# A change to a kernel

A Trainium2 kernel in Tile. Each change is traced through the code before it is run; then its result is given, and at the end why.

## The inputs

From the reference program:

~~~python
D_MODEL = 1024
BATCH = 1
SEQ = 512
DEPTH = 1
DEC_BATCH = 8
DEC_SEQ = 4
PAST_LEN = 4096
PAGE_SIZE = 128
N_RET_HEADS = 4
RET_HEAD_DIM = 256
D_RET = N_RET_HEADS * RET_HEAD_DIM
CHUNK = 128
D_CONV = D_MODEL
CONV_WIDTH = 31
N_MEM = 256
N_XA_HEADS = 4
XA_HEAD_DIM = 256
D_XA = N_XA_HEADS * XA_HEAD_DIM
N_BRANCH = 3
D_FF = 4 * D_MODEL
ROPE_BASE = 10000.0
EPS = 1e-6
D_IN = 4 * D_RET + 2 * D_CONV + D_XA + N_BRANCH * D_MODEL
SPLITS = (D_RET, 2 * D_RET, 3 * D_RET, 4 * D_RET, 4 * D_RET + 2 * D_CONV, 4 * D_RET + 2 * D_CONV + D_XA)
kernel_name = "gated_retention_conformer_memory_decoder_step"
_first_inputs = setup_inputs
_narrow_inputs = setup_inputs
~~~

The reference program's inputs, by name, type and shape:

~~~text
x_prompt: float32 [1, 512, 1024]
x_sample: float32 [8, 4, 1024]
mem_prompt: float32 [1, 256, 1024]
state_ret: float32 [1, 8, 4, 256, 256]
state_conv: float32 [1, 8, 30, 1024]
cache_mem_k: float32 [1, 8, 256, 4, 256]
cache_mem_v: float32 [1, 8, 256, 4, 256]
g_mix: float32 [1, 1024]
w_in: float32 [1, 1024, 10240]
ret_gn_g: float32 [1, 1024]
conv_w: float32 [1, 31, 1024]
conv_b: float32 [1, 1024]
conv_ln_g: float32 [1, 1024]
conv_ln_b: float32 [1, 1024]
w_conv_out: float32 [1, 1024, 1024]
w_out: float32 [1, 1024, 1024]
g_ffn: float32 [1, 1024]
w_up: float32 [1, 1024, 4096]
w_down: float32 [1, 4096, 1024]
g_mem: float32 [1, 1024]
w_mem_kv: float32 [1, 1024, 2048]
g_final: float32 [1024]
~~~

## The kernel

This version passes the check below. Parts that the changes do not touch are left out, as marked.

~~~python
from contextlib import ExitStack
import numpy as np
import concourse.bacc as bacc
import concourse.bass as bass
import concourse.tile as tile
from concourse import mybir
from concourse.bass_utils import run_bass_kernel_spmd
from concourse.masks import make_identity
F32 = mybir.dt.float32
F32R = mybir.dt.float32r
AF = mybir.ActivationFunctionType
ALU = mybir.AluOpType
# ... lines 13 to 57 left out
class Builder:
    def __init__(self, ctx, tc, a, o):
# ... lines 60 to 67 left out
        self.later = []
# ... lines 69 to 111 left out
    def run(self, jobs, end=None):
        def lazy(j):
            g = j()
            if g is not None:
                yield from g
        gens = [lazy(j) for j in jobs]
        while gens:
            for g in list(gens):
                try:
                    next(g)
                except StopIteration:
                    gens.remove(g)
            if len(gens) == 1 and end is not None and self.taps and self.dve_ns < end and self.quota > 0:
                self.tap()
    def mm3(self, out, wh, wl, xh, xl, start, stop):
        mm = self.nc.tensor.matmul
        mm(out, wh, xh, start=start, stop=False)
        mm(out, wh, xl, start=False, stop=False)
        mm(out, wl, xh, start=False, stop=stop)
    def vec(self, n, j):
        return self.vecs[:, VEC[n] + j: VEC[n] + j + 1]
    def post(self, t, fn, ns=0, banks=1):
        self.posts.setdefault(t, []).append((fn, ns, banks))
    @staticmethod
    def two(ap):
        return ap.rearrange("p (a b) -> p a b", a=2)
    def load(self, t):
        if t >= len(self.chunks) or "parts" in self.chunks[t] or "products" in self.chunks[t]:
            return
        w, idx = self.chunks[t]["w"]
        ks = self.chunks[t]["ks"]
        if w == "w_mv":
            src = self.a[w][(idx - 8) // 4][:, 2 * (idx % 4):2 * (idx % 4) + 2].rearrange("p s (k c) -> p s k c", k=4)
        else:
            src = self.a[w][idx].rearrange("p (s k) c -> p s k c", s=2)
        if self.second:
            self.loaded[t] = []
            for k in ks:
                raw = self.mx.tile([P, 4, P], F32, name=self.name("raw"), tag="rawh", bufs=4)
                self.nc.sync.dma_start(out=raw, in_=src[:, k])
                self.loaded[t].append(raw)
            return
        if w == "w_out":
            if idx == 0:
                self.wraw = self.big("wraw", [P, 4, 2, 4, P])
            raw = self.wraw[:, idx]
        elif w in ("w_mem_kv", "w_mv") and idx % 6 > 1:
            if idx % 2 == 0:
                self.pair = self.mx.tile([P, 2, 2, 4, P], F32, name=self.name("raws"), tag="S8", bufs=2)
            raw = self.pair[:, idx % 2]
        else:
            raw = self.mx.tile([P, 2, 4, P], F32, name=self.name("raw"), tag="raw", bufs=2)
        self.nc.sync.dma_start(out=raw[:, :len(ks)], in_=src[:, ks[0]:ks[-1] + 1])
        self.loaded[t] = [raw[:, i] for i in range(len(ks))]
    def prep(self, t):
        if t >= len(self.chunks) or t not in self.loaded:
            return
        parts = []
        raws = self.loaded.pop(t)
        for raw in raws:
            hi = self.sb.tile([P, 4, P], F32R, name=self.name("whi"), tag="whi", bufs=4)
            lo = self.sb.tile([P, 4, P], F32R, name=self.name("wlo"), tag="wlo", bufs=4)
            self.nc.scalar.copy(hi, raw)
            parts.append((hi, lo))
        self.chunks[t]["parts"] = lambda: parts
        for raw, (hi, lo) in zip(raws, parts):
            yield
            self.tt(lo, raw, hi, ALU.subtract)
    def pe_cost(self, t):
        c = self.chunks[t]
        return len(c["hs"]) * len(c["ks"]) * 12 * (115 if c["n"] > 256 else 109)
    def up_rhs(self, h, k, s):
        return self.hs[k % 4][:, h, 2 * (k // 4) + s]
    def group_rhs(self, g):
        a = self.ag[g]
        return lambda h, k, s: a[:, h, k, s * HALF:(s + 1) * HALF]
    def pair_step(self, t):
        c = self.chunks[t]
        mm = self.nc.tensor.matmul
# ... lines 191 to 196 stand in the diff
                    mm(out, w[:, i], xs[i][:, h, SLOT[n]], start=(start and i == 0 and w is wh and h == 0),
                       stop=(i == 3 and w is wl), skip_group_check=True)
        s12, s3 = self.tmp("s12"), self.tmp("s3", HALF)
        s1, s2 = s12[:, :HALF], s12[:, HALF:]
        put = c["put"]
        product("m1", p, True)
        self.nc.scalar.copy(s1, p)
        self.units(1)
        product("m6", q, True)
        self.tt(s2, q, s1, ALU.add)
        self.units(1)
        product("m5", r, True)
        self.units(1)
        self.run([lambda: self.prep(t + 2), lambda: self.prep(t + 3)])
        self.load_to(t + 6)
        self.units(1)
        product("m7", q, False)
        self.tt(s3, q, s1, ALU.add)
        put(3, r, s3)
        self.units(1)
        product("m2", p, False)
        put(0, p, None)
        self.units(1)
        product("m4", q, False)
        put(2, q, s1)
        low = c["evac"](1)
        self.units(1)
        product("m3", r, False)
        put(1, r, s2)
        low()
        self.later.append(c["evac"](0))
        self.run([f() for f, _, _ in self.posts.pop(t, [])])
        self.pe_ns += 10500
        self.dve_ns = max(self.dve_ns, self.pe_ns)
    def load_to(self, t):
        while self.loads <= t:
            self.load(self.loads)
            self.loads += 1
    def units(self, n):
        for _ in range(n):
            next(self.wgen, None)
    def quarter(self, u, i):
        if u < 16:
            t = self.mx.tile([P, 4, P], F32, name=self.name("rq"), tag="rq%d" % i, bufs=1)
            src = self.a["w_up"][2 * u + i // 2].rearrange("p (s k) c -> p s k c", s=2)[:, i % 2]
        else:
            t = self.mx.tile([P, 4, P], F32, name=self.name("rq"), tag="rq%d" % (i % 4), bufs=1)
            src = self.a["w_last"][i % 4, i // 4]
        self.nc.sync.dma_start(out=t, in_=src)
        self.rq[(u, i)] = t
    def high(self, src):
        hi = self.mx.tile([P, 4, P], F32R, name=self.name("sh"), tag="sh", bufs=8)
        lo = self.mx.tile([P, 4, P], F32R, name=self.name("sl"), tag="sl", bufs=8)
        self.nc.scalar.copy(hi, src)
        return src, hi, lo
    def low(self, s):
        src, hi, lo = s
# ... lines 254 to 260 stand in the diff
            m1 = self.high(a11)
            self.tt(s3, a11, a21, ALU.subtract)
            yield
            self.tt(s2, a22, s3, ALU.subtract)
            yield
            m6 = self.high(s2)
            w["m1"] = self.low(m1)
            self.quarter(u + 1, 0)
            yield
            self.tt(a21, a21, a22, ALU.add)
            yield
            m5 = self.high(a21)
            w["m6"] = self.low(m6)
            yield
            m7 = self.high(s3)
            w["m5"] = self.low(m5)
            self.quarter(u + 1, 2)
            yield
            m2 = self.high(a12)
            w["m7"] = self.low(m7)
            yield
            m4 = self.high(a22)
            w["m2"] = self.low(m2)
            yield
            self.tt(a12, a12, s2, ALU.subtract)
            yield
            m3 = self.high(a12)
            w["m4"] = self.low(m4)
            self.quarter(u + 1, 3)
            yield
            w["m3"] = self.low(m3)
            self.quarter(u + 1, 1)
            yield
        held = []
        for h, x in ((0, None), (2, None), (None, 0), (3, None), (None, 1), (1, None), (None, 2), (None, 3),
                     (4, None), (5, None), (6, None), (7, None)):
            if h is None:
                self.scale_back(x)()
            else:
                held.append((h, self.high(self.rq[(16, h)])))
                if len(held) > 1:
                    self.residue(*held.pop(0))
            yield
        self.residue(*held.pop(0))
        yield
    def residue(self, i, r):
        self.res[i] = self.low(r)
        if i < 4:
            self.quarter(16, 4 + i)
    def step(self, t):
        c = self.chunks[t]
        if "products" in c:
            return self.pair_step(t)
        self.quota = c.get("quota", 99)
        pt = self.mv_step(t) if "mv" in c else c["last"]() if "last" in c else self.dense(c)
        self.pe_ns += self.pe_cost(t)
        self.dve_ns = max(self.dve_ns, self.pe_ns)
        self.after(t, c, pt)
    def dense(self, c):
        mm = self.nc.tensor.matmul
        pt = self.ps.tile([P, 2, 512], F32, name=self.name("pp"), tag="pp", bufs=2)
        parts = c["parts"]()
        n, nk = c["n"], 4 * len(c["ks"])
        x = c["rhs"]()
        if isinstance(x, tuple):
            x = lambda h, k, s, x=x: x[h][:, k, s * n:(s + 1) * n]
        for k in range(nk):
            w = [parts[k // 4][i][:, k % 4] for i in range(2)]
            for i, h in ((0, 0), (0, 1), (1, 0)):
                for s in c["hs"]:
                    mm(pt[:, s, :n], w[i], x(h, k, s), start=(k == 0 and i == h),
                       stop=(k == nk - 1 and i == 1))
        return pt
    def after(self, t, c, pt):
# ... lines 335 to 340 left out
        self.run([lambda: self.prep(t + 2)])
        if c.get("ffn"):
            self.load_to(t + 6)
        self.units(c.get("units", 0))
        later, self.later = self.later, []
        self.run(later)
        jobs = [lambda: c["evac"](pt)]
        if c.get("late"):
            self.run([f() for f, _, _ in posts])
            posts = []
        tails, banks = [], 0
        for f, _, nb in posts:
            if banks + nb > 4:
                self.run(jobs + tails, end)
# ... lines 355 to 359 left out
        if sum(ns for _, ns, _ in posts) > 1500:
            self.run(jobs, end)
            self.run(tails, end)
        else:
            self.run(jobs + tails, end)
# ... lines 365 to 367 left out
        while self.taps and self.dve_ns < end and self.quota > 0:
            self.tap()
    def flush(self, c):
        while self.taps and self.taps[0][0] <= c:
            self.taps.pop(0)[1]()
    def evac_mem(self, j):
        def f(pt):
            t = self.tmp("mkv", NM)
            self.nc.scalar.copy(t, pt[:, 0, :NM])
            self.post(self.index[("mem", j)] + 5, lambda: self.mk_scale(j, t))
# ... lines 378 to 706 left out
    def ret_scores(self, h):
# ... lines 708 to 714 left out
        def tail():
            self.sc = self.big("sc", [P, 2, SC_W], F32R)
            for pair in ((0, 1), (2, 3)):
                ts = []
                for jb in pair:
# ... lines 720 to 816 left out
    def ret_upd(self, h, w, gs):
        b = {g: self.bank("up") for g in gs}
# ... lines 819 to 847 left out
    def ln_mean(self):
        self.flush(49)
        b = self.mean_of(self.ysum)
        def tail():
            mean = self.tmp("mean")
            for s in range(2):
                self.nc.scalar.copy(mean[:, s * HALF:(s + 1) * HALF], b[s][:, :HALF])
            self.vsum = self.mx.tile([P, T], F32, name="vsum", tag="ysum")
            sqs = {}
            def sub(c):
                self.tt(self.y[:, c], self.y[:, c], mean, ALU.subtract)
                sqs[c] = self.vsum if c == 0 else self.tmp("sq")
                self.act(sqs[c], self.y[:, c], AF.Square)
            def add(c):
                self.tt(self.vsum, self.vsum, sqs[c], ALU.add)
            self.pipeline(50, NC8, [(0, sub), (2, lambda c: add(c) if c else None)])
        return tail
    def ln_var(self):
        self.flush(50)
        b = self.mean_of(self.vsum)
        def tail():
            r = self.tmp("lnr")
            for s in range(2):
                self.act(r[:, s * HALF:(s + 1) * HALF], b[s][:, :HALF], AF.Sqrt, bias=self.epsc)
            self.v("reciprocal", r, r)
            self.yh = self.big("yh", [P, NC8, T], F32R)
            self.yl = self.big("yl", [P, NC8, T], F32R)
            zs = {}
            def scale(c):
                self.stt(self.y[:, c], self.y[:, c], self.vec("ln_g", c), r, ALU.mult, ALU.mult)
                zs[c] = self.tmp("zs")
                self.act(zs[c], self.y[:, c], AF.Sigmoid, bias=self.vec("ln_b", c))
            def silu(c):
                z = self.y[:, c]
                self.stt(z, z, self.vec("ln_b", c), zs[c], ALU.add, ALU.mult)
                self.nc.scalar.copy(self.yh[:, c], z)
            def low(c):
                self.tt(self.yl[:, c], self.y[:, c], self.yh[:, c], ALU.subtract)
            self.pipeline(51, NC8, [(0, scale), (1, silu), (2, low)])
        return tail
    def conv_rhs(self):
        self.flush(51)
        return self.yh, self.yl
    def evac_conv_out(self, j):
        def f(pt):
            if j == 0:
                self.mh = self.big("mh", [P, NC8, T], F32R)
                self.ml = self.big("ml", [P, NC8, T], F32R)
            t = self.tmp("co")
            self.tt(self.two(t), pt[:, :, :HALF], self.two(self.g1[:, j]), ALU.mult)
            self.tt(t, t, self.m[:, j], ALU.add)
            yield from self.split(self.mh[:, j], self.ml[:, j], t)
        return f
    def evac_out(self, j):
        def f(pt):
            i, par = j // 2, j % 2
            if j == 0:
                self.x1 = self.big("x1", [P, NC8, T])
                self.ssq = self.mx.tile([P, T], F32, name="ssq", tag="ssq")
            if par == 0:
                self.hs.append(self.big("hs", [P, 2, 8, HALF], F32R))
                self.z = self.mx.tile([P, 4, HALF], F32, name=self.name("z"), tag="Z", bufs=2)
            h = self.hs[i][:, :, 2 * par:2 * par + 2]
            x = self.two(self.x1[:, j])
            self.tt(x, pt[:, :, :HALF], self.two(self.xin[j]), ALU.add)
            gf = self.vec("g_ffn", j)
            self.act(h[:, 0], x, AF.Copy, scale=gf)
            sq = self.ssq if j == 0 else self.tmp("sq")
            self.act(sq, self.x1[:, j], AF.Square)
            self.act(self.z[:, 2 * par:2 * par + 2], x, AF.Copy, scale=gf)
            yield
            self.stt(h[:, 1], x, gf, h[:, 0], ALU.mult, ALU.subtract)
# ... lines 920 to 926 stand in the diff
            self.tt(z[:, 1], z[:, 0], z[:, 1], ALU.subtract)
            self.tt(z[:, 0], z[:, 2], z[:, 0], ALU.subtract)
            self.tt(z[:, 2], z[:, 2], z[:, 1], ALU.subtract)
            self.tt(z[:, 3], z[:, 3], z[:, 2], ALU.subtract)
            yield
            yield from self.split(self.hs[i][:, 0, 4:], self.hs[i][:, 1, 4:], z)
        return tail
    def ffn_scale(self):
        b = self.mean_of(self.ssq)
        def tail():
            self.v2 = self.tmp("v2")
            for s in range(2):
                self.act(self.v2[:, s * HALF:(s + 1) * HALF], b[s][:, :HALF], AF.Identity, bias=self.epsc)
            self.rs2 = self.mx.tile([P, T], F32, name="rs2", tag="rs2")
            self.nc.scalar.copy(self.rs2, self.v2)
            self.act(self.mx.tile([P, 1], F32, name="warm", tag="warm"), self.epsc, AF.Sqrt)
        return tail
    def scale_x(self, j):
        def tail():
            self.tt(self.x1[:, j], self.x1[:, j], self.v2, ALU.mult)
        return tail
    def invert(self, i):
        def tail():
            r = self.rs2[:, 68 * i:68 * i + 68]
            self.v("reciprocal", r, r)
        return tail
    def act_tile(self, g):
        if g not in self.ag:
            self.ag[g] = self.big("a", [P, 2, 4, T], F32R)
        return self.ag[g]
    def evac_up(self, k):
        def f(pt):
            a = self.act_tile(0)
            r = self.tmp("r")
            self.act(self.two(r), pt[:, :, :HALF], AF.Relu)
            self.act(r, r, AF.Square)
            yield from self.split(a[:, 0, k], a[:, 1, k], r)
        return f
    def put_pair(self, u):
        def put(i, src, add):
            if i == 3:
                self.z = self.mx.tile([P, 4, HALF], F32, name=self.name("z"), tag="Z", bufs=2)
            d = self.z[:, ORDER[i]]
            if add is None:
                self.act(d, src, AF.Relu)
            else:
                self.tt(d, src, add, ALU.add)
        return put
    def evac_pair(self, u):
        def f(par):
            z, a = self.z[:, 2 * par:2 * par + 2], self.act_tile(u // 2)
            k = 2 * (u % 2) + par
            self.act(z if par else z[:, 0], z if par else z[:, 0], AF.Relu)
            self.act(z, z, AF.Square)
            def high():
                self.nc.scalar.copy(self.two(a[:, 0, k]), z)
            def low():
                self.tt(self.two(a[:, 1, k]), z, self.two(a[:, 0, k]), ALU.subtract)
            def scaled():
                self.tt(z, z, self.two(self.rs2), ALU.mult)
                high()
                self.later.append(low)
            if u > 13:
                return scaled
            high()
            return low
        return f
    def scale_back(self, j):
        def tail():
            self.tt(self.x1[:, j], self.x1[:, j], self.rs2, ALU.mult)
        return tail
    def evac_down(self, g, j):
        def f(pt):
            x = self.two(self.x1[:, j])
            self.tt(x, pt[:, :, :HALF], x, ALU.add)
        return f
    def last_step(self, j):
        pt = self.ps.tile([P, 2, 512], F32, name=self.name("pp"), tag="pp", bufs=2)
        a = self.ag[7]
        for k in range(4):
            wh, wl = [w[:, j % 4] for w in self.res[4 * (j // 4) + k]]
            self.mm3(pt[:, 0, :FIRST], wh, wl, a[:, 0, k, :FIRST], a[:, 1, k, :FIRST], k == 0, k == 3)
        return pt
    def evac_last(self, j):
        def f(pt):
            x = self.x1[:, j, :FIRST]
            if j > 1:
                self.tt(self.fsq, self.fsq, self.fsq7, ALU.add)
            self.tt(x, pt[:, 0, :FIRST], x, ALU.add)
            sq = self.tmp("sq", FIRST) if j else self.mx.tile([P, FIRST], F32, name="fsq", tag="ssq")
            self.act(sq, x, AF.Square)
            if j == 0:
                self.fsq = sq
            self.fsq7 = sq
        return f
    def residual(self, b):
        banks = [self.bank("xr") for _ in range(2)]
        for r in range(2):
            o = FIRST + r * P
            for j in range(4):
                self.nc.tensor.transpose(banks[r][:, j * P:(j + 1) * P], self.x1[:, 4 * b + j, o:o + P], self.ident)
        def tail():
            if b == 0:
                self.xr = self.big("xr", [P, 2, D])
                self.yr = self.big("yr", [P, 2, D])
                self.gf = self.big("gf", [P, D])
                self.nc.sync.dma_start(out=self.gf, in_=self.a["g_row"])
                self.acc = self.mx.tile([P, 8], F32, name="acc", tag="warm")
            for r in range(2):
                self.nc.scalar.copy(self.xr[:, r, 512 * b:512 * b + 512], banks[r])
        return tail
    def tok_step(self, r, b):
        pt = self.bank("tok")
        a, o = self.ag[7], FIRST + r * P
        for k in range(4):
# ... lines 1042 to 1048 stand in the diff
        def f(pt):
            sl = slice(512 * b, 512 * b + 512)
            x, y, g = self.xr[:, r, sl], self.yr[:, r, sl], self.gf[:, sl]
            acc = self.acc[:, 4 * r:4 * r + 4]
            if r == b == 0:
                self.fin()
            self.tt(x, pt, x, ALU.add)
            self.act(self.tmp("sqd", 512), x, AF.Square, accum_out=acc[:, b:b + 1])
            if b == 0:
                self.tt(y, x, g, ALU.mult)
                yield
                self.v("tensor_scalar", acc[:, 2:3], acc[:, 0:1], 1.0 / D, EPS, op0=ALU.mult, op1=ALU.add)
                return
            self.act(acc[:, 3:4], acc[:, 1:2], AF.Sqrt, scale=1.0 / D, bias=acc[:, 2:3])
            if r:
                for j in range(5, 7):
                    self.item(j)
            yield
            yield
            self.v("reciprocal", acc[:, 3:4], acc[:, 3:4])
            self.act(self.yr[:, r, :512], self.yr[:, r, :512], AF.Copy, scale=acc[:, 3:4])
            self.stt(y, x, acc[:, 3:4], g, ALU.mult, ALU.mult)
            self.nc.scalar.dma_start(out=self.o["yr"][r][:, :512], in_=self.yr[:, r, :512])
            self.nc.sync.dma_start(out=self.o["yr"][r][:, 512:], in_=y)
            if r:
                self.item(7)
        return f
    def final(self):
        b = self.bank("fin")
        self.nc.tensor.matmul(b[:, :FIRST], self.ones, self.fsq, start=True, stop=False)
        self.nc.tensor.matmul(b[:, :FIRST], self.ones, self.fsq7, start=False, stop=True)
        def tail():
            self.fr = self.tmp("fr", FIRST)
            self.act(self.fr, b[:, :FIRST], AF.Sqrt, bias=self.epsc)
            self.v("reciprocal", self.fr, self.fr)
        return tail
    def item(self, j):
        x = self.x1[:, j, :FIRST]
        self.stt(x, x, self.vec("g_final", j), self.fr, ALU.mult, ALU.mult)
        if j % 2:
            self.nc.sync.dma_start(out=self.o["y"][:, j - 1:j + 1], in_=self.x1[:, j - 1:j + 1, :FIRST])
    def outs(self, js):
        def tail():
            for j in js:
                self.item(j)
                yield
        return tail
    def store(self, dst, src):
        self.post_now_store.append((dst, src))
    def cur(self, key):
        return self.index[key]
    def build(self):
        nc = self.nc
        self.post_now_store = []
        self.s8, self.vf, self.w = {}, {}, {}
        self.vecs = self.const("vecs", [P, NVEC])
        nc.scalar.dma_start(out=self.vecs[:, :64], in_=self.a["vecs"][:, :64])
        memt = [self.mx.tile([P, 2, NM], F32, name=self.name("memt"), tag="memt", bufs=4) for _ in range(4)]
        base = [("mem", j) for j in range(8)] + [("mv", b, i) for b in range(2) for i in range(4)]
        mix = [("qx", 0, 0), ("qx", 0, 1), ("qx", 1, 0), ("qx", 1, 1), ("qx", 2, 0), ("qx", 2, 1), ("g2", 0), ("g2", 1),
               ("qx", 3, 0), ("qx", 3, 1)] + [("g2", j) for j in range(2, 8)]
        for h in range(NH):
            for n in ("k", "q", "v"):
                mix += [(n, h, 0), (n, h, 1)]
            for c in range(2):
                mix += [("g", h, c), ("g0", h, c)]
        seq = list(base)
        glu = 0
        for i, k in enumerate(mix):
            while glu < 8 and GLU_AT[glu] == i:
                seq += [("a", glu), ("gt", glu)]
# ... lines 1120 to 1126 stand in the diff
        self.index = {k: i for i, k in enumerate(seq)}
        ix = self.index
        hx = lambda: (self.hh, self.hl)
        self.chunks = []
        for k in seq:
            n = k[0]
            d = dict(ahead=4, hs=(0, 1), ks=(0, 1), n=HALF, rhs=hx)
            if n == "mem":
                d.update(w=("w_mem_kv", k[1]), ahead=6, hs=(0,), n=NM, rhs=lambda: (self.memh, self.meml),
                         evac=self.evac_mem(k[1]))
            elif n == "mv":
                d.update(w=("w_mv", 8 + 4 * k[1] + k[2]), ahead=6, hs=(0,), n=NM, mv=k[1:], evac=self.evac_mv(*k[1:]))
            elif n == "qx":
                d.update(w=("w_in", 48 + 2 * k[1] + k[2]), evac=self.evac_qx(k[1], k[2]))
            elif n == "g2":
                d.update(w=("w_in", 72 + k[1]), evac=self.evac_gate2(k[1]))
            elif n == "a":
                d.update(w=("w_in", 32 + k[1]), evac=self.evac_a(k[1]))
            elif n == "gt":
                d.update(w=("w_in", 40 + k[1]), evac=self.evac_gt(k[1]))
            elif n in ("k", "q"):
                d.update(w=("w_in", (8 if n == "k" else 0) + 2 * k[1] + k[2]), evac=self.evac_rope(n, k[1], k[2]))
            elif n == "v":
                d.update(w=("w_in", 16 + 2 * k[1] + k[2]), evac=self.evac_v(k[1], k[2]))
            elif n == "g":
                d.update(w=("w_in", 24 + 2 * k[1] + k[2]), evac=self.evac_g(k[2]))
            elif n == "g0":
                d.update(w=("w_in", 56 + 2 * k[1] + k[2]), evac=self.evac_gate0(k[2]))
            elif n == "g1":
                d.update(w=("w_in", 64 + k[1]), evac=self.evac_gate1(k[1]))
            elif n == "co":
                d.update(w=("w_conv_out", k[1]), rhs=self.conv_rhs, evac=self.evac_conv_out(k[1]))
            elif n == "wo":
                d.update(w=("w_out", k[1]), rhs=lambda: (self.mh, self.ml), evac=self.evac_out(k[1]),
# ... lines 1161 to 1174 stand in the diff
                d.update(ks=(1,), last=lambda r=k[1], b=k[2]: self.tok_step(r, b), parts=None,
                         evac=self.evac_tok(k[1], k[2]))
            if n in ("up", "pair", "dn", "last", "tok"):
                d.update(ffn=True, ahead=4 if n == "up" else 0)
            self.chunks.append(d)
        first = [self.mx.tile([P, 4, P], F32, name=self.name("raw"), tag="raw0", bufs=2) for _ in range(2)]
        w0 = self.a["w_mem_kv"][0].rearrange("p (s k) c -> p s k c", s=2)
        for s in range(4):
            nc.sync.dma_start(out=memt[s], in_=self.a["memT"][:, 2 * s:2 * s + 2])
            if s < 2:
                nc.sync.dma_start(out=first[s], in_=w0[:, s])
        self.loaded[0] = first
        self.load(1)
        self.cc = self.const("cc", [P, NCC])
        nc.scalar.dma_start(out=self.cc, in_=self.a["cc"])
        nc.scalar.dma_start(out=self.vecs[:, 64:], in_=self.a["vecs"][:, 64:])
        xt = self.big("xt", [P, 4, D])
        xs = self.mx.tile([TS, D], F32, name="xs", tag="P5")
        def x_load(i):
            if i < 4:
                nc.sync.dma_start(out=xt[:, i], in_=self.a["xp"][i * P:(i + 1) * P])
            else:
                nc.sync.dma_start(out=xs, in_=self.a["xs"])
        self.epsc = self.const("epsc", [P, 1])
        nc.vector.memset(self.epsc, EPS)
        self.ident = self.const("ident", [P, P])
        make_identity(nc, self.ident)
        self.ones = self.const("ones", [P, P])
        nc.vector.memset(self.ones, 1.0 / D)
        self.qsp = self.const("qsp", [P, 2, 2, P])
        self.vst = self.const("vst", [P, 256], F32R)
        self.pm = self.mx.tile([P, 2, 2, P], F32, name="pm", tag="pk")
        self.qall = self.const("qall", [P, 2, P])
        for t in (self.qsp, self.pm, self.qall):
            nc.gpsimd.memset(t, 0.0)
        rstd = self.mx.tile([P, 7], F32, name="rstd", tag="rstd")
        nc.vector.memset(rstd, 1.0)
        dump = self.tmp("dump", 1)
        self.act(dump, self.epsc, AF.Sqrt)
        def square(x, i):
            p = x.shape[0]
            self.act(self.mx.tile([P, D], F32, name=self.name("sqd"), tag="ext", bufs=2)[:p], x, AF.Square,
                     accum_out=rstd[:p, i:i + 1])
        def normalise(xs, i):
            r = rstd[:, i:i + len(xs)]
            self.act(r, r, AF.Sqrt, scale=1.0 / D, bias=self.epsc)
            yield
            self.v("reciprocal", r, r)
            for n, x in enumerate(xs):
                yield
                if n:
                    self.v("tensor_scalar", x, x, r[:x.shape[0], n:n + 1], None, op0=ALU.mult)
                else:
                    self.act(x, x, AF.Copy, scale=r[:, n:n + 1])
        memhl = self.big("memhl", [P, 2, NC8, NM], F32R)
        self.memh, self.meml = memhl[:, 0], memhl[:, 1]
        mb = self.bank("warm")
        for _ in range(WARM):
            nc.tensor.matmul(mb[:, :P], self.ones, self.ones, start=True, stop=True)
        def mem_split(k):
            gm, src = self.vec("g_mem", k), memt[k // 2][:, k % 2]
            self.act(self.memh[:, k], src, AF.Copy, scale=gm)
            yield
            self.stt(self.meml[:, k], src, gm, self.memh[:, k], ALU.mult, ALU.subtract)
        def weight(i):
            hi = self.sb.tile([P, 4, P], F32R, name=self.name("whi"), tag="whi", bufs=4)
            lo = self.sb.tile([P, 4, P], F32R, name=self.name("wlo"), tag="wlo", bufs=4)
            parts0.append((hi, lo))
            yield from self.split(hi, lo, first[i])
        def mem_square(i):
            def tail():
                sq = self.msq
# ... lines 1247 to 1257 left out
        for i in range(2):
            self.run([lambda: weight(i)] + [lambda k=k: mem_split(k) for k in range(4 * i, 4 * i + 4)])
        self.loaded.pop(0)
        self.chunks[0]["parts"] = lambda: parts0
        self.run([lambda: self.prep(1)])
        for i in range(2):
            self.post(1 + i, lambda i=i: mem_square(i))
        self.post(4, self.mem_rms, 900)
# ... lines 1266 to 1279 left out
                gm = self.vec("g_mix", k)
                self.act(self.hh[:, k, :SEQ], b, AF.Copy, scale=gm)
                yield
                self.stt(self.hl[:, k, :SEQ], b, gm, self.hh[:, k, :SEQ], ALU.mult, ALU.subtract)
            return tail
        def xs_transpose():
            b = self.bank("xst")
            for k in range(NC8):
                nc.tensor.transpose(b[:, k * TS:(k + 1) * TS], xs[:, k * P:(k + 1) * P], self.ident[:TS, :TS])
            def tail():
                g = self.vecs[:, VEC["g_mix"]:VEC["g_mix"] + 8].unsqueeze(2).to_broadcast([P, NC8, TS])
                t = self.tmp("xsg", NC8 * TS).rearrange("p (k t) -> p k t", k=NC8)
                self.tt(t, b[:, :NC8 * TS].rearrange("p (k t) -> p k t", k=NC8), g, ALU.mult)
                yield from self.split(self.hh[:, :, SEQ:], self.hl[:, :, SEQ:], t)
            return tail
        for i in range(5):
            self.post((0, 1, 3, 4, 5)[i], lambda i=i: (lambda: x_load(i)))
            self.post((3, 4, 5, 6, 7)[i], lambda i=i: (lambda: x_square(i)))
        self.post(5, lambda: (lambda: normalise([xt[:, 0], xt[:, 1]], 2)))
        self.post(8, lambda: (lambda: normalise([xt[:, 2], xt[:, 3], xs], 4)))
        for k in range(NC8):
            self.post((10, 11, 12, 12, 13, 13, 14, 15)[k], lambda k=k: x_transpose(k), 450)
        self.post(10, xs_transpose, 250)
        def consts():
            def tail():
                self.m = self.big("m", [P, NC8, T])
                self.y = self.big("y", [P, NC8, T])
                for w in range(2):
                    self.load_s8(self.a["cmk"][0, w], ("k", w))
                self.cs = self.const("cossin", [P, 2, T])
                nc.sync.dma_start(out=self.cs, in_=self.a["cs"])
            return tail
        self.post(ix[("mv", 1, 3)], consts)
        def at(key, d, fn, *args):
            self.post(ix[key] + d, lambda: fn(*args), *PE_NS.get(fn.__name__, (0, 0)))
        for h in range(NH):
            at(("qx", h, 1), 1, self.xa1, h)
            at(("qx", h, 1), 3, self.xa2, h)
            at(("qx", h, 1), 4, self.xa3, h)
            at(("qx", h, 1), 5, self.xa4, h)
            assert ix[("g2", 2 * h)] > ix[("qx", h, 1)] + 5
            if h < 3:
                assert ix[("qx", h + 1, 1)] + 1 > ix[("qx", h, 1)] + 4
        def dec_load(h):
            def tail():
                self.dec = self.mx.tile([P, SEQ + P + TS], F32, name=self.name("dec"), tag="dec")
                nc.sync.dma_start(out=self.dec, in_=self.a["dec"][h])
            return tail
        for h in range(NH):
            at(("k", h, 0), 0, dec_load, h)
            at(("k", h, 1), 3, self.ret_k, h)
            at(("q", h, 1), 2, self.ret_scores, h)
            at(("v", h, 1), 1, self.ret_intra_s, h)
            at(("v", h, 1), 2, self.ret_v, h)
            at(("v", h, 1), 3, self.ret_o, h)
            at(("g0", h, 1), 0, self.ret_state, h)
            at(("g0", h, 1), 1, self.ret_back, h)
            for i in range(4):
                k, d = (("g0", h, 1), (2, 3, 4, 4)[i]) if h < 3 else (("co", 0), UPD3 + i)
                at(k, d, self.ret_upd, h, i // 2, (2 * (i % 2), 2 * (i % 2) + 1))
            if h < 3:
                for w in range(2):
                    at(("g0", h, 1), 5 + 2 * w, self.load_s8, self.a["st"][h + 1, w], ("s", w))
        at(("g", 3, 0), 0, self.ln_mean)
        at(("g1", 1), 0, self.ln_var)
        for b in range(2):
            at(("last", 3 + 2 * b), 0, self.residual, b)
        at(("tok", 0, 1), 0, lambda: self.outs(range(3)))
        at(("tok", 1, 0), 0, lambda: self.outs(range(3, 5)))
        self.xin = {}
        def xin_load(j):
            def tail():
# ... lines 1352 to 1365 stand in the diff
            at(("dn", 3, i), 0, self.invert, i)
            if i > 3:
                at(("dn", 6, 4 + i // 2), 0, self.scale_back, i)
        pending = []
        for t in range(len(self.chunks)):
            if t == ix[("wo", 0)]:
                self.second_phase()
                for j in range(2):
                    xin_load(j)()
            self.step(t)
            for dst, src in pending:
                nc.sync.dma_start(out=dst, in_=src)
            pending = self.post_now_store
            self.post_now_store = []
        self.flush(99)
        self.phase.__exit__(None, None, None)
def _constants():
    f = np.float32
    inv = np.power(10000.0, -np.arange(0, 256, 2, dtype=f).astype(np.float64) / 256).astype(f)
    pos = np.concatenate([np.arange(SEQ), np.tile(4096 + np.arange(NS), NB)]).astype(f)
    ang = (pos[None, :] * inv[:, None]).astype(np.float64)
    cs = np.stack([np.cos(ang), np.sin(ang)], axis=1).astype(f)
    gam = 1.0 - np.exp2(-5.0 - np.arange(NH, dtype=np.float64))
    j = np.arange(P)
    diff = np.arange(SEQ)[None, :] - j[:, None]
    dec = np.where(diff >= 0, gam[:, None, None] ** np.maximum(diff, 0)[None], 0.0) * SCALE
    s = np.arange(P)
    ok, b, i = (s % 32) < 8, 2 * (s // 32) + (s % 32) // 4, s % 4
    b2, part = s // 16, (s % 16) // 4
    same = (part < 2)[:, None] & ok[None, :] & (b2[:, None] == b[None, :]) & (i[:, None] <= i[None, :])
    msk = np.where(same[None], gam[:, None, None] ** (-(i[None, :, None] + 1.0)), 0.0) * SCALE
    kds = gam[:, None, None] ** (3.0 - np.tile(np.arange(NS), NB)[None, None, :]) * SCALE + np.zeros((1, P, 1))
    cc = np.zeros((P, NCC))
    for h in range(NH):
        for blk in range(4):
            cc[:, C_KDEC + 4 * h + blk] = gam[h] ** (511 - (P * blk + j)) * SCALE
        cc[:, C_GQ + h] = gam[h] ** (i + 1.0)
        for w in range(2):
            cc[:, C_PAR + w] = (b2 % 2 == w) & (part < 3)
        cc[:, C_G4 + h] = gam[h] ** 4
    return cs, np.concatenate([dec, msk, kds], axis=2).astype(f), cc.astype(f)
def _tiles(w):
    k, n = w.shape
    return w.reshape(k // D, NC8, P, n // P, P).transpose(0, 3, 2, 1, 4).reshape(-1, P, NC8, P)
def _rows(x):
    return x.reshape(x.shape[0], NC8, P).transpose(2, 1, 0)
def kernel(**inputs):
    f = {k: np.asarray(v) for k, v in inputs.items()}
    cs, dec, cc = _constants()
    xs = np.concatenate([f["x_prompt"][0], f["x_sample"].reshape(TS, D)], axis=0)
    cols = [f[n].reshape(NC8, P).T for n in
            ("g_mix", "ret_gn_g", "conv_b", "conv_ln_g", "conv_ln_b", "g_ffn", "g_mem", "g_final")]
    cols.append(f["conv_w"][0].reshape(CW, NC8, P).transpose(2, 1, 0).reshape(P, NC8 * CW))
    sconv = np.zeros((P, NC8, NB, XS), np.float32)
    sconv[:, :, :, :EXT] = f["state_conv"][0].reshape(NB, EXT, NC8, P).transpose(3, 2, 0, 1)
    ck = f["cache_mem_k"][0].reshape(4, 2, NM, NH, 2, P).transpose(3, 1, 5, 0, 4, 2)
    cv = f["cache_mem_v"][0].reshape(4, 2, 2, P, NH, 256).transpose(4, 1, 3, 0, 2, 5)
    st = f["state_ret"][0].reshape(4, 2, NH, 2, P, 256).transpose(2, 1, 4, 0, 3, 5)
    ins = {
        "xT": _rows(xs), "xp": f["x_prompt"][0], "xs": f["x_sample"].reshape(TS, D), "memT": _rows(f["mem_prompt"][0]),
        "vecs": np.concatenate(cols, axis=1),
        "cs": cs, "dec": dec, "cc": cc,
        "sconv": sconv.reshape(P, NC8, NB * XS), "cmk": ck, "cmv": cv, "st": st,
        "w_mem_kv": _tiles(f["w_mem_kv"][0][:, :D]),
        "w_mv": f["w_mem_kv"][0][:, D:].reshape(NC8, P, 2, 512).transpose(2, 1, 0, 3), "w_in": _tiles(f["w_in"][0]),
        "w_conv_out": _tiles(f["w_conv_out"][0]), "w_out": _tiles(f["w_out"][0]),
        "w_up": _tiles(f["w_up"][0])[:, :, [0, 2, 4, 6, 1, 3, 5, 7]], "w_down": _tiles(f["w_down"][0]),
        "w_last": f["w_down"][0][-512:].reshape(4, P, 2, 4, P).transpose(0, 2, 1, 3, 4),
        "g_row": np.broadcast_to(f["g_final"], (P, D)),
    }
    ins = {k: np.ascontiguousarray(v) for k, v in ins.items()}
    outs = {"y": (P, NC8, FIRST), "yr": (2, P, D), "mkv": (8, P, NM), "mv": (2, 2, P, 512), "stp": (NH, P, 512), "sts": (NH, 2, P, 4, 2, 256),
# ... lines 1438 to 1458 left out
~~~

## The check

Each version is built for the chip and then run in the instruction-level simulator with its race detector on. The run must end, and the outputs must be finite and agree with the reference within bounds. A version can fail by a data race, a semaphore race, a deadlock, NaN or inf, wrong values, a read of memory that it has not written, or a refusal by the build. The simulator fills memory that was never written with NaN and refuses most reads of bytes that still belong to an earlier tile. Tile gives a tile its slot at its first write; tiles of one tag take their slots in the order in which the code first writes them, while other ready work may be reordered; a deadlock over slots is found when the kernel is built.

## Change 1, to the kernel above

~~~diff
--- before.py
+++ after.py
@@ -191,6 +191,8 @@
         p, q, r = [self.bank(n)[:, :HALF] for n in "pqr"]
         wts, xs = c["products"](), c["slots"]()
         def product(n, out, start):
+            while n not in wts:
+                self.units(1)
             wh, wl = wts[n]
             for i in range(4):
                 for w, h in ((wh, 0), (wh, 1), (wl, 0)):
@@ -254,7 +256,7 @@
         self.tt(lo, src, hi, ALU.subtract)
         return hi, lo
     def weights(self):
-        for u in range(2, 16):
+        for u in range(1, 16):
             a11, a12, a21, a22 = [self.rq[(u, i)] for i in range(4)]
             s3, s2 = [self.mx.tile([P, 4, P], F32, name=self.name("s"), tag="ss", bufs=2) for _ in range(2)]
             w = self.wp[u] = {}
@@ -920,7 +922,7 @@
             if j:
                 self.tt(self.ssq, self.ssq, sq, ALU.add)
             if par:
-                self.post(self.index[("wo", j + 1) if j < 7 else ("up", 1)], lambda z=self.z: self.sums(i, z))
+                self.post(self.index[("wo", j + 1) if j < 7 else ("up", 0)], lambda z=self.z: self.sums(i, z))
         return f
     def sums(self, i, z):
         def tail():
@@ -1042,7 +1044,7 @@
             wh, wl = [self.wide(w) for w in self.res[4 * b + k]]
             xh, xl = [a[:, h, k, o:o + P] for h in range(2)]
             self.mm3(pt, xh, xl, wh, wl, k == 0, k == 3)
-            if r == b == 0 and k == 1:
+            if r == b == 0 and k == 2:
                 self.fin = self.final()
         return pt
     def evac_tok(self, r, b):
@@ -1120,7 +1122,7 @@
                 glu += 1
             seq.append(k)
         seq += [("g1", j) for j in range(8)] + [("co", j) for j in range(8)] + [("wo", j) for j in range(8)]
-        seq += [("up", k) for k in range(4)]
+        seq += [("up", 0), ("up", 1), ("pair", 1)]
         for u in range(2, 16):
             seq += [("pair", u)] + [("dn", u // 2 - 1, 4 * (u % 2) + j) for j in range(4)]
         seq += [("last", j) for j in range(8)] + [("tok", r, b) for r in range(2) for b in range(2)]
@@ -1161,14 +1163,14 @@
                          units=k[1] // 6)
             elif n == "up":
                 d.update(w=("w_up", k[1]), late=k[1] == 0, rhs=lambda: self.up_rhs, evac=self.evac_up(k[1]),
-                         units=2 + k[1] // 2)
+                         units=3 + k[1])
             elif n == "pair":
                 d.update(products=lambda u=k[1]: self.wp.pop(u), slots=lambda: self.hs, put=self.put_pair(k[1]),
                          evac=self.evac_pair(k[1]))
             elif n == "dn":
                 g = k[1]
                 d.update(w=("w_down", 8 * (g // 2) + k[2]), ks=(g % 2,), rhs=lambda g=g: self.group_rhs(g),
-                         evac=self.evac_down(g, k[2]), units=1 + (g == 6 and k[2] > 3))
+                         evac=self.evac_down(g, k[2]), units=1 + (g == 6 and k[2] > 3) + (g < 7 and k[2] == 7))
             elif n == "last":
                 d.update(ks=(1,), hs=(0,), last=lambda j=k[1]: self.last_step(j), parts=None, evac=self.evac_last(k[1]))
             else:
@@ -1352,14 +1354,14 @@
                 self.xin[j] = self.tmp("xin")
                 nc.sync.dma_start(out=self.xin[j], in_=self.a["xT"][:, j])
             return tail
-        self.loads = ix[("pair", 2)]
+        self.loads = ix[("pair", 1)]
         self.hs, self.ag, self.rq, self.wp, self.res = [], {}, {}, {}, {}
         self.wgen = self.weights()
         for j in range(2, 8):
             at(("wo", j), -2, xin_load, j)
         at(("wo", 7), 1, self.ffn_scale)
         for i in range(4):
-            at(("wo", 2 + i), 0, lambda i=i: (lambda: self.quarter(2, (0, 2, 3, 1)[i])))
+            at(("wo", 2 + i), 0, lambda i=i: (lambda: self.quarter(1, (0, 2, 3, 1)[i])))
         for j in range(8):
             at(("pair", 2) if j < 2 else ("dn", 0, j - 2) if j < 6 else ("pair", 3), 0, self.scale_x, j)
         for i in range(8):
~~~

### Trace

1. The hunks, in order.
 - `product` gains `while n not in wts: self.units(1)`, touching the weight generator.
 - `weights` starts at `u = 1`, touching `rq0..3`, `ss`, `sh`, `sl`.
 - The last `sums` post moves from `("up", 1)` to `("up", 0)`, touching the `Z` tile and `hs[3]`.
 - `final()` is issued at `k == 2`, touching bank `fin`.
 - The sequence becomes `up 0, up 1, pair 1, pair 2, dn(0,0..3), pair 3, ...`.
 - Units become `3 + k[1]` for `up`, plus one for each `dn` with `k[2] == 7`.
 - `self.loads` starts at `ix[("pair", 1)]`, and the first quarters are those of `u = 1`.

2. Can the `while` loop spin for ever, or miss a product? One `u` of `weights` has 11 yields. `m1` appears at step 3, `m6` at 5, `m5` at 6, `m7` at 7, `m2` at 8, `m4` at 10, `m3` at 11. Units before `pair 1`: `wo` 6 and 7 give 2, `up 0` gives 3, `up 1` gives 4, total 9. `pair 1` adds 7, giving 16, which is step 5 of `u = 2`. The units inside `pair 2` precede each later product by 1, 2, 4, 5, 6 and 7, so a start at step 4 would suffice. `wp.pop(2)` finds its dict, made at unit 12, and the generator still fills that same dict. `pair 3` starts at 27, again step 5. The loop body never runs there, and later starts are only further ahead.

3. Does the generator finish before `last`? It has 15 × 11 + 13 = 178 steps. Units: 9 + 7 + 14 × 11 + 4 + 7 = 181. Before `pair 15` the count is 165, exactly the end of `u = 15`. `scale_back(0)` is step 168, inside `pair 15`, after the evacuation of `dn(6,0)`; `scale_back(3)` is step 173, after that of `dn(6,3)`. Step 178 falls in `dn(6,6)`, so all eight `res` entries exist for `last_step`.

4. Do the 8 slots of `sh` and `sl` run out? A pair never starts with its generator beyond step 11 of its own `u`. Before `pair 15` seven tiles are live; `high(rq[(16,0)])` takes the eighth after `m1` is issued, and the next comes after product `m6`, when `m1` has its last reader in the code already. No wait on later work results.

5. Do the quarters arrive in code order? `quarter(1, (0,2,3,1)[i])` is posted at `wo` 2 to 5, and the first `next` of the generator is in `wo 6`. The sources are `w_up[2]` and `w_up[3]`, the two tiles that `up 2` and `up 3` used. Closed.

6. Is `hs[3][:, :, 4:]` written before `pair 1` reads it through `SLOT`? `evac_out(7)` runs in `after` of `wo 7` and posts to `up 0`, whose posts run with `late`. That is two chunks before `pair 1`. Closed by `self.run([f() for f, _, _ in posts])`.

7. Do loads and preps still meet? With `up 0` numbered 0, `load_to(6)` fetches `dn(0,0..2)` and `up 1` fetches `dn(0,3)`: four `rawh` tiles for 4 slots. `pair 1` preps chunks 4 and 5. `pair 2` asks for 5, gone from `loaded`, and preps 6 before loading `dn(0,4)`. What `ahead` does stands in left-out lines; no failure follows from the printed ones.

8. Who writes group 0 of the activations before `dn(0,0)` reads it? `evac_up(0)` and `evac_up(1)` write `a[:, 0, k]` and `a[:, 1, k]` for k = 0, 1. `evac_pair(1)` uses `act_tile(1 // 2)`, tile 0, with `k = 2 * (u % 2) + par`, so k = 2 for `par` 0 and k = 3 for `par` 1.

9. At the end of `pair 1`, `low = c["evac"](1)` writes the high half of k = 3, and `low()` its low half. Then `self.later.append(c["evac"](0))` writes the high half of k = 2 at once, but its low half, `self.tt(self.two(a[:, 1, k]), z, ...)`, is only put on `self.later`. When is that list run? The printed drain is `later, self.later = self.later, []` in `after`. `step` leaves early for pairs with `return self.pair_step(t)`, so `after` does not run for a pair.

10. The next chunk is now `pair 2`. `pair_step` never runs `self.later`; it appends its own closure, so the list holds two. The `self.units` and `self.run` calls inside it do not touch the list: the weight generator and `prep` do not run it, and the posts printed for `pair 2` are `scale_x(0)` and `scale_x(1)`.

11. Then comes `dn(0,0)`. `step` calls `self.dense(c)` first and `self.after(t, c, pt)` last. `dense` has nk = 4 and loops `for i, h in ((0, 0), (0, 1), (1, 0))` with `group_rhs(0)`. At k = 2, h = 1 it reads `a[:, 1, 2, 0:HALF]` and then the second half. The only instruction writing those bytes, the deferred `low` of `pair 1`, is emitted in `after` of this same chunk, behind the matmuls.

12. Can the automatic ordering save it? Dependencies follow the order of accesses in the code: the read comes first, so the later write waits on the matmuls and not the reverse. No schedule puts the write first. The `while` hunk concerns weights and does not reach `self.later`.

13. Does this repeat? `pair 3` is followed by `dn(0,4)`, whose `after` drains its `low` before `pair 4` and `dn(1,0)`. Only `pair 1`, being the odd half of a group whose `dn` comes with no drained chunk between, is exposed. Its partner `pair 2` writes group 1, which `dn(0,*)` does not read.

14. `final()` at `k == 2`: `fsq` and `fsq7` are complete after `last 7`, and `self.fin` is set before `evac_tok(0, 0)` calls it. Harmless.

15. Weighing: the only fault found is the read of the low half of k = 2 in the first `a` tile, certain on every schedule. Those bytes are fresh to that tile, so they are either unwritten or left from an earlier tile. The read itself should be stopped before any output could turn NaN. The forecast is a read of unwritten memory at `dn(0,0)`.

Verdict before the run: it reads memory that it has not written, or goes out of bounds (chance of passing: 3 in 100).

### Result

The version read memory that it had not written, or went out of bounds.

~~~text
RuntimeError: Attempt to read data for sbuf tensor a_1215_9150 (id: 970) accessed memory that's potentially conflicting with
  - ml_1062_7981 (line 85, 
~~~

## Trying a fix

Steps 9 to 11 found this. The cut message names `a_1215_9150` (id 970), evidently group 0's tile, against `ml_1062_7981`, whose bytes it likely takes over. The low half of k = 2 has no writer before `dn(0,0)`, so `pair_step` must run the inherited `self.later` before that chunk.

~~~diff
--- before.py
+++ after.py
@@ -204,4 +204,6 @@
         product("m1", p, True)
         self.nc.scalar.copy(s1, p)
+        later, self.later = self.later, []
+        self.run(later)
         self.units(1)
         product("m6", q, True)
~~~

The deferred `low` of `pair 1` now stands inside `pair 2`, ahead of the matmuls of `dn(0,0)`, and before `put(3, ...)` takes a new `Z` tile. Every other pair finds the list empty, because at least two drained chunks precede it. The patch allocates nothing, so slot counts stay as they were. What remains is a fault that the early stop hid, in the left-out lines or the moved `final()`; none is visible. Chance of passing: 88 in 100.

The patched version passed the check.

The run confirms that emitting the deferred write inside `pair 2` cures the fault. It gives up no part of the change and proves no hunk alone, and the patched version was not run on a chip. "`pair_step` must run the inherited `self.later`" is too strong: `step` could empty the queue before `return self.pair_step(t)`. That `a_1215_9150` is group 0's tile is inferred, since the cut message names no group. The message itself names `ml` as the conflicting tile, but the placing of both tiles by `big` stands in left-out lines.

## Why change 1 failed

The deciding rule is that Tile orders conflicting accesses as the code emits them: a read emitted before its only writer gets old bytes, since the later write is made to wait for the read. Before the change `up 0` to `up 3` filled group 0 through `evac_up`, and each pair was followed by `dn` chunks that ran the queue before its group was read. A chip would be harmed too, by using stale low parts (not run).

The trace in hindsight. Steps 9 to 11 decided it, and they hold. Recounted and confirmed: 11 yields per `u`, 9 units before `pair 1`, 16 before `pair 2`, 27 before `pair 3`, 165 before `pair 15`, and 178 generator steps against 181 units. Step 15 left open whether the bytes were unwritten or left from an earlier tile; the message points to an earlier tile. Step 7 rested partly on left-out lines about `ahead`; the patched version leaves the loads and preps alone and passed, so no fault came from there. The passing run showed no second fault either.

To carry over. When chunks are reordered around a step that only queues a deferred write, find where the queue is emptied and check that this comes before the first reader in emission order.
